# A change to a kernel

A Trainium2 kernel in Tile. Each change is traced through the code before it is run; then its result is given, and at the end why.

## The inputs

From the reference program:

~~~python
D_MODEL = 2048
BATCH = 1
SEQ = 128
DEPTH = 1
DEC_BATCH = 1
DEC_SEQ = 256
PAST_LEN = 128
GRID_W = 64
GLA_HEADS = 4
GLA_DK = 128
GLA_DV = 256
GLA_KEY_WIDTH = GLA_HEADS * GLA_DK
GLA_VAL_WIDTH = GLA_HEADS * GLA_DV
GLA_RANK = 16
GLA_TAU = 16.0
FOURIER_GROUPS = 4
FOURIER_GROUP_DIM = 256
FOURIER_WIDTH = FOURIER_GROUPS * FOURIER_GROUP_DIM
IN_COLS = 2 * GLA_KEY_WIDTH + 2 * GLA_VAL_WIDTH + 2 * GLA_RANK + FOURIER_WIDTH
FFN_HIDDEN = ((8 * D_MODEL + 3 * 256 - 1) // (3 * 256)) * 256
N_MOD = 6
EPS = 1e-6
kernel_name = "hybrid_gla_fnet_diffusion_step"
_drawn_inputs = setup_inputs
def setup_inputs(seed: int = 0) -> dict:
    key = jax.random.key(seed)
    ks = jax.random.split(key, 32)
    f32 = jnp.float32
    nrm = lambda i, shape, s: (jax.random.normal(ks[i], shape, f32) * s)
    gain = lambda i, shape: 1.0 + 0.05 * jax.random.normal(ks[i], shape, f32)
    st_shape = (DEC_BATCH, DEPTH, GLA_HEADS, GLA_DK, GLA_DV)
    return {
        'x_prompt': nrm(0, (BATCH, SEQ, D_MODEL), 1.0),
        'x_sample': nrm(1, (DEC_BATCH, DEC_SEQ, D_MODEL), 1.0),
        'state_gla_fwd': nrm(2, st_shape, 1.0),
        'state_gla_bwd': nrm(3, st_shape, 1.0),
        'c': nrm(4, (DEC_BATCH, D_MODEL), 1.0),
        'c_ctx': nrm(5, (D_MODEL,), 1.0),
        'w_ada': nrm(6, (DEPTH, D_MODEL, N_MOD * D_MODEL), D_MODEL ** -0.5),
        'b_ada': nrm(7, (DEPTH, N_MOD * D_MODEL), 0.02),
        'norm_pre_mix': gain(8, (DEPTH, D_MODEL)),
        'norm_post_mix': gain(9, (DEPTH, D_MODEL)),
        'norm_pre_ffn': gain(10, (DEPTH, D_MODEL)),
        'norm_post_ffn': gain(11, (DEPTH, D_MODEL)),
        'w_in': nrm(12, (DEPTH, D_MODEL, IN_COLS), D_MODEL ** -0.5),
        'w_a2_fwd': nrm(13, (DEPTH, GLA_RANK, GLA_KEY_WIDTH), GLA_RANK ** -0.5),
        'b_a_fwd': nrm(14, (DEPTH, GLA_KEY_WIDTH), 0.1),
        'w_a2_bwd': nrm(15, (DEPTH, GLA_RANK, GLA_KEY_WIDTH), GLA_RANK ** -0.5),
        'b_a_bwd': nrm(16, (DEPTH, GLA_KEY_WIDTH), 0.1),
        'gla_out_norm': gain(17, (DEPTH, GLA_HEADS, GLA_DV)),
        'w_br_gla': nrm(18, (DEPTH, GLA_VAL_WIDTH, D_MODEL), GLA_VAL_WIDTH ** -0.5),
        'w_br_four': nrm(19, (DEPTH, FOURIER_WIDTH, D_MODEL), FOURIER_WIDTH ** -0.5),
        'w_gate': nrm(20, (DEPTH, D_MODEL, 2 * D_MODEL), D_MODEL ** -0.5),
        'b_gate': nrm(21, (DEPTH, 2 * D_MODEL), 0.02),
        'w_out': nrm(22, (DEPTH, D_MODEL, D_MODEL), D_MODEL ** -0.5),
        'w_ffn_gate': nrm(23, (DEPTH, D_MODEL, FFN_HIDDEN), D_MODEL ** -0.5),
        'w_ffn_up': nrm(24, (DEPTH, D_MODEL, FFN_HIDDEN), D_MODEL ** -0.5),
        'w_ffn_down': nrm(25, (DEPTH, FFN_HIDDEN, D_MODEL), FFN_HIDDEN ** -0.5),
    }
def setup_inputs(seed=0):
    import zlib
    import numpy as np
    out = dict(_drawn_inputs(seed))
    spreads = {}
    factors = {'state_gla_fwd': 6.813, 'state_gla_bwd': 6.951, 'gla_out_norm': 3.031, 'b_gate': 8.0}
    for name, (base, spread) in spreads.items():
        noise = np.random.default_rng([zlib.crc32(name.encode()), seed]).standard_normal(out[name].shape)
        drawn = base * np.exp(spread * noise) if base else spread * noise
        out[name] = __import__('jax').numpy.asarray(drawn.astype(out[name].dtype))
    for name, factor in factors.items():
        out[name] = (out[name] * factor).astype(out[name].dtype)
    return out
~~~

## The kernel

This version passes the check below. Parts that the changes do not touch are left out, as marked.

~~~python
import math
from contextlib import ExitStack
import numpy as np
import concourse.bass as bass
import concourse.tile as tile
from concourse import mybir
from concourse._compat import with_exitstack
from concourse.masks import make_identity
F32 = mybir.dt.float32
F32R = mybir.dt.float32r
U32 = mybir.dt.uint32
U16 = mybir.dt.uint16
AF = mybir.ActivationFunctionType
ALU = mybir.AluOpType
PSUM = bass.MemoryType.PSUM
DRAM = bass.MemoryType.DRAM
ENG = mybir.EngineType
P = 128
D = 2048
KT = D // P
TC = 128
TL = 256
T = TC + TL
CH = 64
NH = 4
# ... lines 26 to 33 left out
G = 1024
# ... lines 35 to 42 left out
HC, HL = TC // 2 + 1, TL // 2 + 1
HT = HC + HL
HO = TC // 2 - 1 + TL // 2 - 1
C_CR = C_SEL3 + 96
D_CE, D_CS = 0, 129
D_CB = D_CS + 128
# ... lines 49 to 51 left out
D_SB = D_SA + HL
ND = D_SB + HC
NC = C_CR + ND
def _constants():
# ... lines 56 to 58 left out
    same = (j // CH) == (i // CH)
# ... lines 60 to 81 left out
    d[:, D_CS : D_CS + 128] = cs
# ... lines 83 to 89 left out
    d[:, D_TA + HC : D_TA + HT] = pt[TL][0][:P]
    d[0, D_TB + HC : D_TB + HT] = pt[TL][0][P]
    d[1 : 1 + HC, D_TB : D_TB + HC] = pt[TC][0][:HC]
    d[: HL - 2, D_SA : D_SA + HL] = pt[TL][1][1 : HL - 1]
    d[: HC - 2, D_SB : D_SB + HC] = pt[TC][1][1 : HC - 1]
    return c
@with_exitstack
def tile_step(ctx: ExitStack, tc: tile.TileContext, a, o):
    nc = tc.nc
    PE, ACT, DVE, POOL, SP = nc.tensor, nc.scalar, nc.vector, nc.gpsimd, nc.sync
    ctx.enter_context(nc.allow_non_contiguous_dma(reason="small column loads"))
    const = ctx.enter_context(tc.tile_pool(name="const", bufs=1))
    actp = ctx.enter_context(tc.tile_pool(name="actp", bufs=1))
    wp = ctx.enter_context(tc.tile_pool(name="wp", bufs=4))
    dram = ctx.enter_context(tc.tile_pool(name="dram", bufs=1, space=DRAM))
# ... lines 105 to 108 left out
    POOL.memset(eps_t, EPS)
    POOL.memset(ones, 1.0)
# ... lines 111 to 120 left out
    selr = const.tile([P, 64], F32, name="selr")
    tmp1 = const.tile([P, 1], F32, name="tmp1")
    ctx.enter_context(tc.manual_schedule(engines={ENG.PE, ENG.Activation, ENG.DVE, ENG.Pool}))
    segs = ((0, TC, 0), (TC, T, 1))
    def alloc_A():
        return tuple(actp.tile([P, KT, T], F32R, tag=f"A_{n}", name=f"A_{n}") for n in ("hi", "lo"))
    def alloc_r(t, name):
        return tuple(actp.tile([P, 8, T], F32R, tag=f"{t}_{n}", name=f"{name}_{n}") for n in ("hi", "lo"))
    def halves(t):
        tl = [actp.tile([P, 8, T], F32, tag=f"{t}_{n}", name=f"{t}{n}") for n in ("hi", "lo")]
        return lambda k: tl[k // 8][:, k % 8, :], tl
    def two(w, i):
        return [w[i, 0], w[i, 1]]
    srcs = [a["w_v"][k] for k in range(KT)]
    QK = (4, 5, 6, 7, 2, 3)
    GF, FO0 = 22, 24
    for i in QK:
        srcs += two(a["w_in"], i)
    kinds = {}
    for i in range(32):
        srcs += two(a["w_gate"], i)
        if i >= FO0:
            g, kh = divmod(i - FO0, 2)
            for n in range(2):
                kinds[len(srcs)] = f"p{n}"
# ... lines 146 to 152 stand in the diff
        mix_order.append(("a", i))
        if i % 2 == 0 and n_b < KT:
            mix_order.append(("b", n_b))
            n_b += 1
    for b, i in mix_order:
        if b == "o":
            srcs += two(a["w_in"], 8 + i)
        elif b == "b":
            kinds[len(srcs)] = "fold"
            srcs.append(a["w_br_four"][i])
        else:
            srcs.append(a["w_br_gla"][i])
    for i in range(KT):
        srcs += two(a["w_out"], i)
    HEAD = 3
    ffn_order = [(kind, 0, j) for j in range(FC) for kind in "gu"]
    def down_src(c, n, kh):
        return a["w_d"][c, 2 * n : 2 * n + 2, :, 512 * kh : 512 * kh + 512].rearrange("i p x -> p i x")
    first = [two(a["w_" + kind], j) for kind, _, j in ffn_order[:HEAD]]
    srcs += [f[g] for g in range(2) for f in first]
    for kind, _, j in ffn_order[HEAD:]:
        srcs += two(a["w_" + kind], j)
    srcs = iter(enumerate(srcs))
    raws, ready = [], []
    def load(raw=None):
        n, src = next(srcs, (0, None))
        if src is not None:
            kind = kinds.get(n)
            if kind == "p0":
                raw = fold_in[0].tile([P, G], F32, tag="rp0", name="rp0")
            elif raw is None:
                raw = wp.tile([P, G], F32, tag="raw", name="raw", bufs=2)
# ... lines 185 to 187 left out
    def fold(raw):
        ws = fold_in[0].tile([P, 2, 4, P], F32, tag="ws", name="ws")
        w = raw.rearrange("p (g i c) -> p i g c", g=4, i=2)
        DVE.tensor_add(ws[:, 0], w[:, 0], w[:, 1])
        DVE.tensor_sub(ws[:, 1], w[:, 1], w[:, 0])
        return ws.rearrange("p i g c -> p (i g c)")
    half_done = []
    def split(at=None, eng=DVE, hold=False, defer=None):
        if raws:
            raw, kind = raws.pop(0)
            if kind == "p0":
                first_of.append(raw)
                return
            if kind == "p1":
                r0 = first_of.pop()
                ws = fold_in[0].tile([P, G], F32, tag="ws", name="ws")
                DVE.tensor_add(ws, r0, raw)
                DVE.tensor_sub(r0, r0, raw)
                for x in (ws, r0):
# ... lines 207 to 217 left out
            def rest():
                ACT.copy(hi, raw)
# ... lines 220 to 229 left out
    def push(at=None, eng=DVE, hold=False):
# ... lines 231 to 238 left out
    def step(side):
        if side is not None:
            next(side, None)
    def gemm(dst, w, x, kts, n=P, n0=0, k0=0, first=True, last=True):
        for k in range(kts):
            for j, (wi, xi) in enumerate(((0, 0), (0, 1), (1, 0))):
# ... lines 245 to 248 left out
    def proj(pool, x, dst, side=None):
        p = pool.tile([P, T], F32, tag="mm", name="pmm")
        for g in range(2):
# ... lines 252 to 254 left out
            step(side)
    def paced(gen, rate):
        due = 0.0
        while True:
            due += rate[0]
            while due >= 1.0:
                due -= 1.0
                if next(gen, 1) is not None:
                    return
            yield
    def split_act(hi, lo, src):
        ACT.copy(hi, src)
        DVE.tensor_sub(lo, src, hi.bitcast(F32))
    def tok_sum(dst, *src):
        for t in range(3):
            for n, s in enumerate(src):
# ... lines 271 to 278 left out
        ACT.activation(dst, src, AF.Sqrt, bias=eps_t[:, 0:1], scale=scale)
        DVE.reciprocal(dst, dst)
    def rows(pool, dst, r, bufs=2):
# ... lines 282 to 284 left out
        PE.matmul(dst, ones, dg, start=True, stop=True)
    hf_d = dram.tile([P, KT, T], F32, name="hf_d")
    hT = alloc_A()
    psm = ctx.enter_context(tc.tile_pool(name="psm", bufs=3, space=PSUM))
    pss = ctx.enter_context(tc.tile_pool(name="pss", bufs=5, space=PSUM))
    with ExitStack() as s:
        pa = s.enter_context(tc.tile_pool(name="pa", bufs=1))
        spad = pa.tile([P, KT, 32], F32, name="spad")
        POOL.memset(spad, 0.0)
        pb = s.enter_context(tc.tile_pool(name="pb", bufs=2))
        slabs = {}
        def load_slab(kb):
            slabs[kb] = [pb.tile([P, KT // 2, 256], F32, tag="slab", name="slab", bufs=5) for _ in range(2)]
            for n, sl in enumerate(slabs[kb]):
# ... lines 299 to 304 left out
        def split_w(kb, defer):
# ... lines 306 to 308 left out
            if kb == 0:
                ACT.copy(hi, raw)
            split(defer=defer)
            if kb:
                ACT.copy(hi, raw)
            defer.append(lambda: DVE.tensor_sub(lo, raw, hi.bitcast(F32)))
            return take(), (hi, lo)
        xn, xnt = halves("C")
        for q in range(4):
            SP.dma_start(
                xnt[q // 2][:, 4 * (q % 2) : 4 * (q % 2) + 4, :], a["xT"][:, 4 * q : 4 * q + 4, :],
            )
        load_slab(0)
        SP.dma_start(cols, a["b_ada"])
        SP.dma_start(norms, a["norms"])
        cst = pa.tile([P, 2], F32, name="cstA")
        SP.dma_start(cst, a["consts"][:, C_SELS : C_SELS + 2])
        load_w(0)
        load_slab(1)
        load_w(1)
        wlr = pa.tile([P, KT, 32], F32, name="wlr")
        def load_later():
            SP.dma_start(wlr, a["w_lr"])
            SP.dma_start(coef[:, 0:2], a["consts"][:, C_COEF : C_COEF + 2])
            SP.dma_start(bgate, a["b_gate"])
            SP.dma_start(gnorm, a["gnorm"])
            SP.dma_start(selr, a["consts"][:, C_SELR : C_SELR + 64])
        def fold_h(kb):
            f, h = xn(kb), scr[:, kb % 8, :]
            for n, (e0, e1, c0, c1) in enumerate(((1, 128, TC + 1, T - 1), (HL + 1, HT - 1, 1, TC - 1))):
                m = e1 - e0
                up, down = h[:, c0 : c0 + m], h[:, c1 : c1 - m : -1]
                DVE.tensor_add(f[:, e0:e1], up, down)
                o0 = HT + n * (HL - 2)
                DVE.tensor_sub(f[:, o0 : o0 + m], up, down)
# ... lines 344 to 350 stand in the diff
        pgm = pss.tile([P, 512], F32, tag="side", name="pgm")
        pgv, pmod = pgm[:, 0:256], pgm[:, 256:264]
        px = pss.tile([P, T], F32, tag="side", name="px")
        def gemv(kb, ks=range(KT)):
            slab = slabs[kb]
            for k in ks:
                q = 32 * (k % 4)
                PE.matmul(
                    pgv[q : q + 32, :], spad[:, k, :], slab[k // (KT // 2)][:, k % (KT // 2), :],
                    start=k < 4, stop=k >= KT - 4,
                )
        def passes(w):
            return ((0, w[0]), (0, w[1]), (1, w[0]))
        def vprod(kb, w, parts, ts=range(3)):
            js = passes(w)
            tg = [(t, g) for t in ts for g in range(2)]
            if kb < KT - 1:
                order = [(j, t, g) for j in parts for t, g in tg]
            else:
                order = [(j, t, g) for t, g in tg for j in parts]
            for j, t, g in order:
                x_, w_ = js[j]
                PE.matmul(
                    pv[2 * t + g], hT[x_][:, kb, t * P : (t + 1) * P], w_[:, g * 512 : (g + 1) * 512],
                    start=kb == 0 and j == 0, stop=kb == KT - 1 and j == 2,
                )
        xacc = [pa.tile([P, T], F32, name=f"xacc{u}") for u in range(XU)]
        lracc = pa.tile([P, T], F32, name="lracc")
        def flush(acc, first, dst=None):
            if first:
                DVE.tensor_copy(acc, px)
            else:
                DVE.tensor_add(dst if dst is not None else acc, acc, px)
        def xprod(u, kb, w):
            def mm():
                for j, (x_, w_) in enumerate(passes(w)):
                    PE.matmul(px, w_[:, u * P : (u + 1) * P], hT[x_][:, kb, :], start=j == 0, stop=j == 2)
            return mm, lambda dst=None: flush(xacc[u], kb == 0, dst)
        def lrprod(kb):
            def mm():
                for q in range(4):
                    PE.matmul(
                        px[32 * q : 32 * q + 32, :], wlr[:, kb + q, :], scr[:, (kb + q) % 8, :], start=True, stop=True,
# ... lines 394 to 404 left out
        warm(px, spad, 11)
        for t in range(3):
            for n, q in enumerate(qs):
                PE.matmul(
                    px[:, t * P : t * P + 64], q[:, t * P : (t + 1) * P], ones[:, 0:64], start=n == 0, stop=n == 1,
                )
        gemv(0, range(KT // 2))
        DVE.tensor_scalar_mul(msx, px[:, 0:T:P], 1.0 / D)
# ... lines 413 to 418 left out
        ACT.copy(ev, pgv)
        for t in range(3):
            PE.matmul(px[:, t * P : (t + 1) * P], r0[:, t : t + 1].to_broadcast([P, P]), ident, start=True, stop=True)
        rstd = pa.tile([P, T], F32, name="rstdA")
        prev = None
        for kb in range(KT):
# ... lines 425 to 447 left out
            DVE.tensor_mul(xr, xn(kb), rstd if kb else px)
# ... lines 449 to 451 left out
            if kb:
                ev = pb.tile([P, 256], F32, tag="ev", name="ev")
                ACT.copy(ev, pgv)
# ... lines 455 to 485 left out
            else:
                ACT.copy(rstd, px)
# ... lines 488 to 503 left out
        qk = actp.tile([P, 8, T], F32, tag="C_hi", name="qk")
# ... lines 505 to 521 left out
    adap = ctx.enter_context(tc.tile_pool(name="adap", bufs=1))
    def ada_rest(todo):
        for m in todo:
            for half in range(2):
                acc = adap.tile([P, 2, 1024], F32, tag="adacc", name="adacc")
                for k in range(KT):
                    w = adap.tile([P, 1024], F32, tag="adaw", name="adaw", bufs=2)
# ... lines 529 to 538 left out
                pr = pss.tile([P, 256], F32, tag="side", name="pr")
# ... lines 540 to 546 left out
                ACT.copy(ev, pr)
                yield
                pt = pss.tile([P, 2, P], F32, tag="side", name="ptm")
# ... lines 550 to 555 left out
                bc = lambda v: v[:, 8 * half : 8 * half + 8].unsqueeze(2).to_broadcast([P, 8, 2])
# ... lines 557 to 564 left out
    rate = [1.0]
    ada_gen = ada_rest((2, 3, 4))
    ada = paced(ada_gen, rate)
    mid = ctx.enter_context(ExitStack())
    pk = mid.enter_context(tc.tile_pool(name="pk", bufs=1))
    wnr = pk.tile([P, 8, KT], F32, name="wnr")
    def gate_unit(i, side):
        def dst(p):
            g = pk.tile([P, T], F32, tag="gz", name="gz", bufs=2)
            ACT.activation(g, p, AF.Identity, bias=bgate[:, i : i + 1])
            SP.dma_start(gates_d[i], g)
        proj(psm, hT, dst, side)
    with ExitStack() as s:
        pg = s.enter_context(tc.tile_pool(name="pg", bufs=1))
        cg = actp.tile([P, 8 * T], F32R, tag="C_lo", name="cg")
        tri, a2, lr = cg[:, 0:512], cg[0:98, 768:1792], cg[0:98, 7 * T : 8 * T]
        part = pg.tile([P, 512], F32R, name="a2part")
        raw3 = [pg.tile([P, 768], F32, tag=t, name="raw3") for t in ("la", "lah", "lal")]
        SP.dma_start(raw3[0][:, 0:640], a["consts"][:, 0:640])
        SP.dma_start(raw3[0][:, 640:736], a["consts"][:, C_SEL3 : C_SEL3 + 96])
        for c in range(2):
            src = a["a2"][:, 512 * c : 512 * c + 512]
            for n in range(3):
                SP.dma_start(raw3[1 + c][32 * n : 32 * n + 32, 0:512], src[0:32])
            SP.dma_start(raw3[1 + c][96:98, 0:512], src[32:33].to_broadcast([2, 512]))
        mask = pg.tile([P, 2, CH], U32, name="mask")
        ss = pg.tile([P, 3, 4], F32, name="ss")
        def hf(c):
# ... lines 593 to 598 stand in the diff
                split_act(*out, src)
                return out
            def mm3(dst, w, x, first, last):
                for j, (wi, xi) in enumerate(((0, 0), (0, 1), (1, 0))):
                    PE.matmul(dst, w[wi], x[xi], start=first and j == 0, stop=last and j == 2)
            for h in range(NH):
                vh = [[v[:, t, h * DV : (h + 1) * DV] for v in vr] for t in range(3)]
                kr = pss.tile([P, 3, P], F32, tag="side", name="kr")
                for t in range(3):
                    PE.transpose(kr[:, t, :], kT[:, h, t * P : (t + 1) * P], ident)
                krs = pg.tile([P, 3, P], F32, tag="krs", name="krs")
# ... lines 610 to 615 stand in the diff
                    SP.dma_start(s0[d], a["s0"][d, h])
                if h == 0:
                    yield
                qin, kin, kcr, kout, dec = [], [], [], [], []
                z = [pss.tile([P, n, 2, P], F32, tag="side", name="z") for n in (2, 1)]
                for t in range(3):
                    PE.matmul(
                        z[t // 2][:, t % 2], lr[:, t * P : (t + 1) * P], a2[:, h * 2 * P : (h + 1) * 2 * P],
                        start=True, stop=True,
                    )
                yield
                la = pg.tile([P, 3, 2, P], F32, tag="la", name="la")
                lap = [la[:, 0:2], la[:, 2:3]]
                for n in range(2):
                    ACT.activation(lap[n], z[n], AF.Abs)
                ACT.activation(la, la, AF.Exp, scale=-1.0)
                ACT.activation(la, la, AF.Ln, bias=1.0)
                for n in range(2):
                    DVE.scalar_tensor_tensor(lap[n], z[n], 0.0, lap[n], op0=ALU.min, op1=ALU.subtract)
                lah, lal = (pg.tile([P, 3, 2, P], F32R, tag=t, name=t) for t in ("lah", "lal"))
                split_act(lah, lal, la)
                yield
                if h == 0:
                    yield
                    yield
                for d in range(2):
                    bT = pss.tile([P, T], F32, tag="side", name="bT")
                    for t in range(3):
                        for j, l in enumerate((lah, lal)):
# ... lines 645 to 648 left out
                    sx = pss.tile([P, 2, P], F32, tag="side", name="sx")
                    for j, l in enumerate((lah, lal)):
# ... lines 651 to 666 left out
                    DVE.tensor_mul(kc, chunks(ki)[:, :, d, :], tot.to_broadcast([P, 3, CH]))
# ... lines 668 to 670 left out
                    DVE.tensor_mul(dc, eb[:, e0 : e0 + 1], eb[:, e1 : e1 + 1])
                    qin.append(qi)
                    kin.append(ki)
                    kcr.append(kc)
                    kout.append(ko)
                    dec.append((tot, dc))
                    yield
                ats = []
                for d in range(2):
                    ats.append(pss.tile([P, 3, CH], F32, tag="side", name="at"))
                    for c in range(6):
                        cs = slice(c * CH, (c + 1) * CH)
                        PE.matmul(ats[d][hf(c), c // 2, :], kin[d][:, cs], qin[d][:, cs], start=True, stop=True)
                cr = pss.tile([P, 3, CH], F32, tag="side", name="cr")
                for t in range(3):
                    for d in range(2):
                        c = 2 * t + 1 - d
                        PE.matmul(
                            cr[hf(d), t, :], kcr[d][:, t, :], qin[d][:, c * CH : (c + 1) * CH], start=True, stop=True,
                        )
                for c in range(2):
                    DVE.copy_predicated(
                        att[hf(c), :, c * CH : (c + 1) * CH],
                        mask[hf(c), 0:1, :].to_broadcast([CH, 3, CH]), ats[0][hf(c)],
                    )
# ... lines 696 to 701 stand in the diff
                    DVE.tensor_add(v, v, am[hf(c)])
                for d in range(2):
                    ACT.copy(att[hf(d), :, (1 - d) * CH : (2 - d) * CH], cr[hf(d)])
                for d in range(2):
                    q2 = chunks(qin[d])[:, 1:3, 1 - d, :]
                    DVE.tensor_mul(q2, q2, dec[d][0][:, 1:3, :].to_broadcast([P, 2, CH]))
                yield
                kp = [split2((f"koh{d}", f"kol{d}"), kout[d]) for d in range(2)]
                apt = pg.tile([P, 2, 3, P], F32R, tag="la", name="ap")
                ap = [apt[:, 0], apt[:, 1]]
                split_act(*ap, att)
                yield
                qpt = [pg.tile([P, 2, 3, P], F32R, tag=t, name="qp") for t in ("lah", "lal")]
                qp = [[q[:, d] for q in qpt] for d in range(2)]
                for d in range(2):
                    split_act(*qp[d], qin[d].rearrange("p (t i) -> p t i", t=3))
                sp = [split2((f"s0h{d}", f"s0l{d}"), s0[d]) for d in range(2)]
                S = {}
                for d in range(2):
                    for n in range(2):
                        t = n * (1 + d)
                        dl = pss.tile([P, DV], F32, tag="side", name="dl")
                        mm3(dl, [k[:, n, :] for k in kp[d]], vh[t], True, True)
                        new = pg.tile([P, 1, DV], F32, tag=f"S{d}{n}", name="S")
                        if n == 0:
                            ACT.copy(new[:, 0, :], dl)
# ... lines 728 to 734 left out
                for t in range(3):
                    po = pss.tile([P, DV], F32, tag="side", name="po")
# ... lines 737 to 741 left out
                    ACT.copy(on(t, h), po.rearrange("p (a b) -> p a b", a=2))
# ... lines 743 to 748 left out
            for t in range(3):
                for h in range(NH):
                    z = on(t, h)
                    ACT.mul(z, z, rs[:, t, h : h + 1])
        def keep(t, i):
            return lambda p: ACT.copy(t[:, i, :], p)
        proj(psm, hT, keep(qk, QK[0]), ada)
        plr = pss.tile([P, T], F32, tag="side", name="plr")
        PE.matmul(plr[0:96, :], raw3[0][:, 640:736], qk[:, 7, :], start=True, stop=True)
        ACT.copy(lr[0:96], plr[0:96, :])
        DVE.tensor_sub(lr[64:96], plr[64:96, :], lr[64:96].bitcast(F32))
        POOL.memset(lr[96:98].bitcast(F32), 1.0)
        DVE.tensor_copy(tri, raw3[0][:, 0:512])
        DVE.tensor_copy(mask, raw3[0][:, C_MASK : C_MASK + 2 * CH].rearrange("p (a b) -> p a b", a=2))
        for c in range(2):
            dst = a2.rearrange("p (h d j) -> p d h j", d=2, j=P)[:, c]
            raw, up = (x.rearrange("p (h j) -> p h j", j=P) for x in (raw3[1 + c][0:98, 0:512], part[0:98]))
            ACT.copy(up, raw)
            DVE.tensor_scalar_mul(dst, up.bitcast(F32), coef[0:98, 1:2])
            DVE.scalar_tensor_tensor(dst, raw, coef[0:98, 0:1], dst.bitcast(F32), op0=ALU.mult, op1=ALU.add)
        gl = gla()
        def side():
            while True:
                next(gl, None)
                next(ada, None)
                yield
        sd = side()
        rate[0] = 1.0
# ... lines 777 to 785 stand in the diff
    four_d = dram.tile([KT, P, T], F32, name="four_d")
    with ExitStack() as s:
        pf_ = s.enter_context(tc.tile_pool(name="pdft", bufs=1))
        pw = 448
        cd = pf_.tile([P, ND], F32, name="cd")
        SP.dma_start(cd, a["consts"][:, C_CR:NC])
        d2 = pf_.tile([P, 2 * pw], F32R, name="d2")
        nyq = pf_.tile([P, 2, P], F32, name="nyq")
        POOL.memset(nyq, 0.0)
        bn = pf_.tile([P, HT], F32, name="bn")
        sx = s.enter_context(ExitStack())
        pxe = sx.enter_context(tc.tile_pool(name="pxe", bufs=1))
        fold_in.append(pxe)
        fx = actp.tile([P, 2, 4, T], F32, tag="C_lo", name="fx")
        def fetch(b):
            SP.dma_start(fx[:, b % 2], hf_d[:, 4 * b : 4 * b + 4, :])
        fetch(0)
        fetch(1)
        xe = pxe.tile([P, KT, 2, HT], F32R, name="xe")
        xo = alloc_r("B", "xo")
        wn4 = pxe.tile([P, G], F32, tag="ws", name="wn4")[:, 0 : 32 * KT].rearrange("p (k c) -> p k c", c=32)
        POOL.memset(wn4, 0.0)
        w01 = wnr.rearrange("p (g i) k -> p i k g", i=2)
        DVE.tensor_sub(wn4[:, :, 0:4], w01[:, 0], w01[:, 1])
        bnp = pss.tile([P, HT], F32, tag="side", name="bnp")
        def parts_of(b):
# ... lines 812 to 822 left out
        def folding():
            for b in range(4):
                parts_of(b)
                if b == 3:
                    ACT.copy(bn, bnp)
# ... lines 828 to 832 left out
                next(ada, None)
                yield
        sd = side()
        rate[0] = 0.5
        for i in range(GF, FO0):
            gate_unit(i, sd)
        cl = actp.tile([P, 6 * pw + HT], F32R, tag="C_lo", name="edT")
        pairs = [x[:, n * pw : n * pw + 2 * HT] for x, k in ((cl, 6), (d2, 2)) for n in range(k)]
        eT, dT = pairs[:4], pairs[4:]
        pnr = cl[:, 6 * pw :]
        fs = {}
        done = [0]
        def dft():
            def even(dst, stat):
                PE.matmul(dst, stat(0, P), cd[:, D_TA : D_TA + HT], start=True, stop=False)
                PE.matmul(dst, stat(1, HC + 1), cd[0 : HC + 1, D_TB : D_TB + HT], start=False, stop=True)
            def odd(dst, stat):
                for k, m, c0, o0, o1 in ((0, HL - 2, D_SA, HC, HT), (1, HC - 2, D_SB, 0, HC)):
                    PE.matmul(dst[:, o0:o1], stat(k, m), cd[0:m, c0 : c0 + o1 - o0], start=True, stop=True)
            for g in range(4):
                while done[0] < g + 1:
                    yield
                fe, fd = fs[g]
                xc = [pf_.tile([P, 2, 2, P], F32, tag=f"xc{m}", name="xc") for m in range(2)]
                px = pss.tile([P, 2, 129], F32, tag="side", name="px")
                cb = D_CB + 129 * g
# ... lines 859 to 870 stand in the diff
                for m, (x, part) in enumerate(((eT, even), (dT, odd))):
                    pp = pss.tile([P, HT], F32, tag="side", name="pp")
                    part(pp, lambda k, n: rot[m][0:n, k, off : off + P])
                    split_act(x[g][:, 0:HT], x[g][:, HT:], pp)
                yield
            pn = pss.tile([P, HT], F32, tag="side", name="pn")
            even(pn, lambda k, n: nyq[0:n, k, :])
            ACT.copy(pnr, pn)
            DVE.tensor_sub(pnr[64:96], pn[64:96], pnr[64:96].bitcast(F32))
            yield
        df = dft()
        def side():
            while True:
                next(df, None)
                next(ada, None)
# ... lines 886 to 891 stand in the diff
            if kh == 0:
                pfo = [psm.tile([P, 2 * n], F32, tag="mm", name="pfo") for n in (HT, HO)]
                fs[g] = [pf_.tile([P, n], F32, tag=f"fs{j}", name="fs") for j, n in enumerate((HT, HO))]
            for j, n in enumerate((HT, HO)):
                w, p = grab(), pfo[j]
                for k in range(8):
                    x = xo[kh][:, k, :] if j else xe[:, 8 * kh + k].rearrange("p a c -> p (a c)")
                    c = slice(k * P, (k + 1) * P)
                    PE.matmul(p, w[0][:, c], x[:, 0 : 2 * n], start=kh == k == 0, stop=False)
                    PE.matmul(p[:, 0:n], w[1][:, c], x[:, 0:n], start=False, stop=kh == 1 and k == 7)
                if kh:
# ... lines 903 to 910 stand in the diff
        fold_in.append(pc)
        wn = pc.tile([P, D], F32R, name="wn")
        oT = alloc_r("B", "o")
        def nyq_weights():
            n = D // 2
            for h in range(2):
                wr = pc.tile([P, n], F32, tag="ws", name="wr")
                POOL.memset(wr, 0.0)
                for g in range(4):
                    src = a["w_br_four"][8 * h : 8 * h + 8, 32 * g : 32 * g + 1, (2 * g + 1) * P : (2 * g + 2) * P]
                    SP.dma_start(
                        wr[g : g + 65 : 32, :].rearrange("p (i c) -> p i c", c=P),
                        src.rearrange("i p c -> p i c").to_broadcast([3, 8, P]),
                    )
                    if g % 2:
                        yield
                w = wn[:, n * h : n * h + n]
                ACT.copy(w, wr)
                DVE.tensor_sub(w[32:64], wr[32:64], w[32:64].bitcast(F32))
                yield
        nw = nyq_weights()
        gates, raw_gates = {}, []
        gorder = iter([u for u in mix_order if u[0] != "o"])
        def gate_of():
            u = next(gorder, None)
            if u is not None:
                b, i = u
                g = pc.tile([P, T], F32, tag="gate", name="gate", bufs=4)
                SP.dma_start(g, gates_d[i + (16 if b == "b" else 0)])
                y = None
                if b == "a":
                    y = pc.tile([P, T], F32, tag="yb", name="yb", bufs=4)
                    SP.dma_start(y, four_d[i])
                gates[u] = g, y
                raw_gates.append(g)
# ... lines 946 to 948 left out
        def gcol(p, i):
            pt = pss.tile([P, T], F32, tag="side", name="pt")
            for t in range(3):
                PE.transpose(pt[:, t * P : (t + 1) * P], on(t, i // 2)[:, i % 2, :], ident)
            g = pc.tile([P, T], F32, tag="gs", name="gs")
# ... lines 954 to 956 left out
        def four(i):
            w = grab(hold=True)
            d = pc.tile([P, 2, HT], F32, tag="fd", name="fd")
            y = pc.tile([P, T], F32, tag="yb", name="y", bufs=4)
            for m, x in enumerate((eT, dT)):
                pf = (pss if m else psm).tile([P, 512], F32, tag="side" if m else "mm", name="pf")
                for k in range(4):
                    c = slice(512 * m + k * P, 512 * m + (k + 1) * P)
                    PE.matmul(pf[:, 0 : 2 * HT], w[0][:, c], x[k], start=k == 0, stop=False)
                    PE.matmul(pf[:, 0:HT], w[1][:, c], x[k][:, 0:HT], start=False, stop=m == 1 and k == 3)
                if m == 0:
                    PE.matmul(pf[:, 0:HT], wn[0:96, i * P : (i + 1) * P], pnr[0:96], start=False, stop=True)
                ACT.copy(d[:, m], pf[:, HT : 2 * HT])
                DVE.tensor_add(d[:, m], d[:, m], pf[:, 0:HT])
            g, _ = gates.pop(("b", i))
            for lo, n, base in ((0, TC, 0), (TC, TL, HC)):
                h = n // 2
                DVE.tensor_add(y[:, lo : lo + h], d[:, 0, base : base + h], d[:, 1, base : base + h])
                DVE.tensor_sub(
                    y[:, lo + h : lo + n], d[:, 0, base + h : base : -1], d[:, 1, base + h : base : -1],
                )
            DVE.tensor_mul(y, y, g)
            SP.dma_start(four_d[i], y)
            settle()
        def side():
            while True:
                next(df, None)
                for _ in range(2):
                    next(nw, None)
                next(ada, None)
                yield
        sd = side()
# ... lines 989 to 999 stand in the diff
            if b == "b":
                four(i)
            else:
                if mT is None:
                    mT = alloc_A()
                p = psm.tile([P, T], F32, tag="mm", name="pmm")
                gemm(p, grab(hold=True), oT, 8)
                g, y = gates.pop((b, i))
                DVE.tensor_mul(g, g, p)
                DVE.tensor_add(y, y, g)
                settle()
                if late:
                    split_act(*late.pop())
                late.append((mT[0][:, i, :], mT[1][:, i, :], y))
                step(sd)
            gate_of()
        split_act(*late.pop())
    mid.close()
    mg32, _ = halves("B")
    x1, x1t = halves("C")
    with ExitStack() as s:
        pe = s.enter_context(tc.tile_pool(name="pe", bufs=2))
        hid_of = lambda: tuple(
            pe.tile([P, FC, T], F32R, tag=f"hid_{n}", name=f"hid_{n}", bufs=1) for n in ("hi", "lo")
        )
# ... lines 1025 to 1029 left out
                x1t[q // 2][:, 4 * (q % 2) : 4 * (q % 2) + 4, :], a["xT"][:, 4 * q : 4 * q + 4, :],
            )
        ACT.activation(tmp1, eps_t, AF.Sqrt)
        qs = [pd.tile([P, T], F32, tag=f"qs{n}", name="qs", bufs=1) for n in range(3)]
        def add_sq(total, src, first):
            sq = total if first else pd.tile([P, T], F32, tag="sq", name="sq")
            ACT.activation(sq, src, AF.Square)
            return None if first else sq
        def wout(p, i):
            sq0 = add_sq(qs[0], p, i == 0)
            for lo, hi, c in segs:
                ACT.mul(mg32(i)[:, lo:hi], p[:, lo:hi], mods[:, 2, i, c : c + 1])
            sq2 = add_sq(qs[2], mg32(i), i == 0)
            if i == 0:
                DVE.tensor_mul(qs[1], mg32(i), x1(i))
            else:
                DVE.tensor_add(qs[0], qs[0], sq0)
                pr = pd.tile([P, T], F32, tag="pr", name="pr")
                DVE.tensor_mul(pr, mg32(i), x1(i))
                DVE.tensor_add(qs[1], qs[1], pr)
                DVE.tensor_add(qs[2], qs[2], sq2)
        def wout_last(p, i):
            sq0, sq2 = (pd.tile([P, T], F32, tag="sq", name="sq") for _ in range(2))
            pr = pd.tile([P, T], F32, tag="pr", name="pr")
            ACT.activation(sq0, p, AF.Square)
            for lo, hi, c in segs:
# ... lines 1056 to 1062 stand in the diff
        for i in range(KT):
            p = psm.tile([P, T], F32, tag="mm", name="pmm")
            for g in range(2):
                n = 2 * i + g - 2 * KT
                if n < -6:
                    w = grab()
                else:
                    w = take()
                    if raw2 is None:
                        raw2 = adap.tile([P, 2, G], F32, tag="adacc", name="raw2")
                    if n <= -4:
                        load(raw2[:, n % 2, :])
                    if n <= -5:
                        load()
                    split()
                    if -4 <= n <= -2:
                        split(spare_h.get(n, spare_w))
                    if n >= -4:
                        load()
                    if n == -4:
                        load(raw2[:, 1, :])
                gemm(p, w, mT, 8, k0=8 * g, first=g == 0, last=g == 1)
                if g:
                    if i < KT - 1:
                        wout(p, i)
                    else:
                        last3 = wout_last(p, i)
                step(ada)
            if i == KT - 4:
                for _ in ada_gen:
                    pass
        E0, S0, S12 = (pss.tile([P, 2, 3, 64], F32, tag="side", name="pst") for _ in range(3))
        def wide_sum(dst, *src):
            for t in range(3):
                for n, x in enumerate(src):
# ... lines 1098 to 1102 left out
        prow, prow2 = (pss.tile([P, T], F32, tag="side", name="prow") for _ in range(2))
        def rows2(dst, n):
            for t in range(3):
                PE.matmul(
                    dst[:, t * P : (t + 1) * P], r[:, n, t : t + 1].to_broadcast([P, P]), ident, start=True, stop=True,
# ... lines 1108 to 1132 left out
        def res_a(k):
            (POOL if k else DVE).tensor_add(x1(k), t1s.pop(k), x1(k))
        hp.insert(0, pss.tile([P, T], F32, tag="side", name="pmm"))
# ... lines 1136 to 1145 left out
        zt = [pss.tile([P, T], F32, tag="side", name="z") for _ in range(2)]
# ... lines 1147 to 1150 left out
        def res_b(k):
# ... lines 1152 to 1160 left out
            else:
# ... lines 1162 to 1167 left out
                ACT.copy(h2[0][:, k, :], z)
# ... lines 1169 to 1179 left out
        for k in range(KT + 1):
# ... lines 1181 to 1197 left out
            if k in (9, 12):
                split(None, POOL)
# ... lines 1200 to 1206 left out
        slots = [t[:, n, :] for t, k in (
            (actp.tile([P, 3, G], F32, tag="C_hi", name="u012"), 3), (actp.tile([P, 3, G], F32, tag="C_lo", name="u345"), 3),
            (adap.tile([P, 2, G], F32, tag="adacc", name="u67"), 2),
        ) for n in range(k)]
# ... lines 1211 to 1236 left out
        def left_sums():
# ... lines 1238 to 1242 left out
            def parts(dst, src):
                return [lambda: ACT.copy(dst[0], src), lambda: sub(dst[1], src, f(dst[0]))]
# ... lines 1245 to 1283 left out
        for _, src in srcs:
# ... lines 1285 to 1308 left out
                    e[3] = wp.tile([P, G], F32, tag="raw", name="raw", bufs=2)
                else:
                    e[3] = pf.tile([P, G], F32, tag="raw", name="raw")
# ... lines 1312 to 1329 left out
        def split_next():
# ... lines 1331 to 1338 left out
            ACT.copy(hi, src)
# ... lines 1340 to 1367 left out
        def ada_last():
            m = 5
            acc, wt = (adap.tile([P, 2, 512], F32, tag="adaw", name=n, bufs=2) for n in ("acc5", "w5"))
            for q in range(4):
# ... lines 1372 to 1394 left out
                ACT.copy(ev, pr)
# ... lines 1396 to 1399 left out
                bc = lambda v: v[:, 4 * q : 4 * q + 4].unsqueeze(2).to_broadcast([P, 4, 2])
# ... lines 1401 to 1422 left out
        def products(w, todo, by_tile=False):
            order = [(x, y) for x in ((0, 1),) for y in todo] if by_tile else [((0,), y) for y in todo] + [((1,), y) for y in todo]
            for ws, (dst, stat, mov, first, last, *more) in order:
                for w_ in ws:
                    for m in range(2):
                        for x_ in range(2 - w_):
                            PE.matmul(
                                dst, stat[x_][m], mov(w[w_], m),
                                start=first and w_ == m == x_ == 0, stop=last and w_ == m == 1,
                                skip_group_check=any(more),
# ... lines 1433 to 1440 left out
        pgu = [pss.tile([P, 512], F32, tag="side", name="pgu") for _ in range(5)]
# ... lines 1442 to 1453 left out
        def evict(c, kind):
# ... lines 1455 to 1457 left out
            if kind == "A":
                now.extend([lambda: ACT.copy(sq, B["Q"]), lambda: ACT.copy(s1, B["X"])])
            elif kind == "B":
                now.append(lambda: ACT.copy(s5, B["Z"]))
            elif kind == "C":
                now.append(lambda: silu(g0, B["Q"]))
            elif kind == "E":
                now.append(lambda: ACT.copy(e2, B["X"]))
# ... lines 1466 to 1475 left out
        def turn_hid(dst, t, pool, tag):
# ... lines 1477 to 1481 left out
            pend.extend([lambda: ACT.copy(hi, pt), lambda: DVE.tensor_sub(lo, pt, hi.bitcast(F32))])
            return pt
        Q_DMA = ACT
        def apart(src, mid, dst):
            def op():
                ACT.copy(
# ... lines 1488 to 1491 left out
        def together(src, dst):
            return lambda: ACT.copy(
                dst.bitcast(U16).rearrange("p (x h) -> p h x", h=2), src.bitcast(U16).rearrange("p (h x) -> p h x", h=2),
            )
        def hid_parts(t, src):
            hi, lo = (x[:, :, t * P : (t + 1) * P] for x in hid)
            src = src.rearrange("p (j c) -> p j c", j=FC)
            return [lambda: ACT.copy(hi, src), lambda: DVE.tensor_sub(lo, src, hi.bitcast(F32))]
        def hid_sums(h1, h2):
            r, (hi, lo) = dt["raw"], dt["S"]
            add, sub = DVE.tensor_add, DVE.tensor_sub
            return [
                lambda: add(r[:, 0], h2[:, 0:2], h2[:, 2:4]), lambda: sub(r[:, 1], r[:, 0], h1[:, 0:2]),
                lambda: sub(r[:, 2], h1[:, 2:4], r[:, 1]), lambda: sub(r[:, 3], h1[:, 0:2], h2[:, 0:2]),
                lambda: ACT.copy(hi, r),
# ... lines 1507 to 1510 left out
        def Hd(t, kh):
            return [[x[:, 2 * kh + m, t * P : (t + 1) * P] for m in range(2)] for x in hid]
# ... lines 1513 to 1525 left out
        def to_sums(k, p, c):
            u = dt["out"][turn[0] % 4]
            turn[0] += 1
            ACT.copy(u, p)
            if c == 0:
                SP.dma_start(sums_d[k], u)
            else:
                POOL.dma_start(sums_d[k], u, accum_op=ALU.add)
            d_live[0] -= 1
        def sums_back():
            psums.append(actp.tile([P, 6, 512], F32, tag="B_hi", name="psums"))
            w = [adap.tile([P, 2, 512], F32, tag="adaw", name="back", bufs=2) for _ in range(2)]
            at = dict(q2=unit(0, 0), q3=unit(0, 1), p2=unit(1, 0), p3=unit(1, 1), p4=unit(2, 0), p5=unit(2, 1))
            at.update({k: w[n // 2][:, n % 2, :] for n, k in enumerate(("q1", "p1", "p6", "p7"))})
# ... lines 1540 to 1555 left out
        def add_last(t, n, p, done):
            DVE.tensor_add(unit(t, n), unit(t, n), p)
            ACT.activation(ep[0], unit(t, n), AF.Square, accum_out=ssq[:, t, done : done + 1])
# ... lines 1559 to 1561 left out
        rate[0] = 1.0
        ada = paced(ada_last(), rate)
        ada_at = (('B0', 'B2', 'E0', 'E2', 'F0', 'G1', 'G3', 'H0'), ('A2', 'B0', 'B2', 'E0', 'E2', 'F0', 'G3', 'H1'))
        pd_tiles, hid_last, x1b, done = None, None, None, 0
        d_bank, late_w = {}, []
        for kind, c, i in steps:
# ... lines 1568 to 1575 left out
            if last_c and done >= 2:
# ... lines 1577 to 1581 left out
            if kind == "D":
                w = grab2()
                n, kh = i // 2, i % 2
                if kh == 0:
                    while pend:
                        pend.pop(0)()
                    pool, tag = (pss, "side") if done % 2 or (c, n) == (NFC - 2, 3) else (psm, "mm")
# ... lines 1589 to 1592 left out
                todo = [
                    (pd_tiles[t], [[x[:, 2 * kh + m, t * P : (t + 1) * P] for m in range(2)] for x in h], mov_d, kh == 0, kh == 1)
# ... lines 1595 to 1597 left out
                if kh == 1:
# ... lines 1599 to 1604 left out
                    else:
                        for t in range(3):
                            pend.append(lambda t=t, n=n, p=pd_tiles[t], d=done: add_last(t, n, p, d))
                        if done == 1:
                            pend.append(lambda: DVE.tensor_add(r3, ssq[:, :, 0], ssq[:, :, 1]))
                        done += 1
# ... lines 1611 to 1632 left out
            else:
# ... lines 1634 to 1692 left out
                if (kind == "A" and i < 2) if turned[0] else c < LAST and kind + str(i) in ada_at[c > 1]:
                    step(ada)
# ... lines 1695 to 1702 left out
        bk = [pss.tile([P, 512], F32, tag="side", name="bk") for _ in range(5)]
# ... lines 1704 to 1706 left out
        def block(t, g, fill=()):
            n, kh = d_order[2 + g // 2], g % 2
            stat = [[x[:, 2 * kh + m, t * P : (t + 1) * P] for m in range(2)] for x in hid_last]
            products(late_w[g], [(bk[sums_at[t][g // 2]], stat, mov_d, kh == 0, kh == 1)])
            if kh:
# ... lines 1712 to 1736 left out
        def residual(t, n, on_act=False, later=False):
# ... lines 1738 to 1750 left out
            if on_act:
                POOL.tensor_add(x, x, tmp)
# ... lines 1753 to 1787 left out
def kernel(**inputs):
# ... lines 1789 to 1806 left out
    wi = x["w_in"][0]
# ... lines 1808 to 1812 left out
    d["w_in"] = _tiles(np.concatenate([wi[:, :1024], wi[:, 2048:3072], fo], 1))
# ... lines 1814 to 1839 left out
    for n, shape in (("yT", (P, KT, T)), ("s", (2, NH, DK, DV))):
# ... lines 1841 to 1851 left out
~~~

## The check

Each version is built for the chip and then run in the instruction-level simulator with its race detector on. The run must end, and the outputs must be finite and agree with the reference within bounds. A version can fail by a data race, a semaphore race, a deadlock, NaN or inf, wrong values, a read of memory that it has not written, or a refusal by the build. The simulator fills memory that was never written with NaN and refuses most reads of bytes that still belong to an earlier tile. Tile gives a tile its slot at its first write; tiles of one tag take their slots in the order in which the code first writes them, while other ready work may be reordered; a deadlock over slots is found when the kernel is built.

## Change 1, to the kernel above

~~~diff
--- before.py
+++ after.py
@@ -146,7 +146,7 @@
                 srcs.append(a["w_in"][16 + 2 * g + n, kh])
     mix_order, n_b = [], 0
     for i in range(8):
-        k = (0, 0, 1, 2, 2, 2, 1, 2)[i]
+        k = (0, 1, 1, 2, 1, 2, 1, 2)[i]
         mix_order += [("o", i)] + [("b", n_b + j) for j in range(k)]
         n_b += k
     for i in range(KT):
@@ -344,7 +344,7 @@
             ACT.copy(f[:, 0:HL:P], h[:, TC : TC + P + 1 : P])
             ACT.copy(f[:, HL : HT : HC - 1], h[:, 0:HC : HC - 1])
         def keep_h(q):
-            SP.dma_start(hf_d[:, 8 * q : 8 * q + 8, :], xnt[q])
+            (ACT if q else SP).dma_start(hf_d[:, 8 * q : 8 * q + 8, :], xnt[q])
         scr = actp.tile([P, 8, T], F32, tag="B_lo", name="scr")
         pv = [psm.tile([P, 512], F32, tag="mm", name="pv") for _ in range(3)]
         pv += [pss.tile([P, 512], F32, tag="side", name="pv") for _ in range(3)]
@@ -593,6 +593,9 @@
             return slice(64 * (c % 2), 64 * (c % 2) + 64)
         def chunks(x):
             return x.rearrange("p (t c i) -> p t c i", t=3, c=2)
+        def column(n):
+            src = a["w_in"][16 + n // 2, n % 2].rearrange("p (k c) -> p k c", c=P)[:, :, 0]
+            POOL.dma_start(wnr[:, n // 2, 8 * (n % 2) : 8 * (n % 2) + 8], src)
         def gla():
             def split2(tags, src):
                 out = [pg.tile([P, src.shape[1], src.shape[2]], F32R, tag=t, name="part") for t in tags]
@@ -610,6 +613,9 @@
                 ACT.copy(krs, kr)
                 att = pg.tile([P, 3, P], F32, tag="att", name="att")
                 POOL.memset(att, 0.0)
+                if h:
+                    column(4 * h - 2)
+                    column(4 * h - 1)
                 s0 = []
                 for d in range(2):
                     s0.append(pg.tile([P, 1, DV], F32, tag=f"s0{d}", name="s0"))
@@ -696,6 +702,11 @@
                 yield
                 am = pg.tile([P, 3, CH], F32, tag="am", name="am")
                 POOL.memset(am, 0.0)
+                column(4 * h)
+                column(4 * h + 1)
+                if h == NH - 1:
+                    column(14)
+                    column(15)
                 DVE.copy_predicated(am, mask[:, 1:2, :].to_broadcast([P, 3, CH]), ats[1])
                 for c in range(2):
                     v = att[hf(c), :, c * CH : (c + 1) * CH]
@@ -777,9 +788,6 @@
         for i in QK[1:]:
             proj(psm, hT, keep(qk, i), sd)
         for i in range(GF):
-            if i < 16:
-                src = a["w_in"][16 + i // 2, i % 2].rearrange("p (k c) -> p k c", c=P)[:, :, 0]
-                SP.dma_start(wnr[:, i // 2, 8 * (i % 2) : 8 * (i % 2) + 8], src)
             gate_unit(i, sd)
         for _ in gl:
             pass
@@ -859,12 +867,14 @@
                 for t, (p0, m) in enumerate(((0, P), (P, HC + 1))):
                     PE.matmul(px[0:m, t], fe[:, p0 : p0 + m], cd[:, D_CE : D_CE + 129], start=True, stop=False)
                     PE.matmul(px[0:m, t], bn[:, p0 : p0 + m], cd[:, cb : cb + 129], start=False, stop=True)
+                py = pss.tile([P, 2, P], F32, tag="side", name="py")
+                for t, (p0, m) in enumerate(((0, HL - 2), (HL - 2, HC - 2))):
+                    PE.matmul(py[0:m, t], fd[:, p0 : p0 + m], cd[:, D_CS : D_CS + P], start=True, stop=True)
+                for t, m in enumerate((P, HC + 1)):
                     ACT.copy(xc[0][0:m, t], px[0:m, t, 0:P].unsqueeze(1).to_broadcast([m, 2, P]))
                     ACT.copy(nyq[0:m, t, g : g + 65 : 32], px[0:m, t, P : P + 1].to_broadcast([m, 3]))
-                px = pss.tile([P, 2, P], F32, tag="side", name="px")
-                for t, (p0, m) in enumerate(((0, HL - 2), (HL - 2, HC - 2))):
-                    PE.matmul(px[0:m, t], fd[:, p0 : p0 + m], cd[:, D_CS : D_CS + P], start=True, stop=True)
-                    ACT.copy(xc[1][0:m, t], px[0:m, t].unsqueeze(1).to_broadcast([m, 2, P]))
+                for t, m in enumerate((HL - 2, HC - 2)):
+                    ACT.copy(xc[1][0:m, t], py[0:m, t].unsqueeze(1).to_broadcast([m, 2, P]))
                 yield
                 off = (P - 32 * g) % P
                 rot = [x.rearrange("p t r c -> p t (r c)") for x in xc]
@@ -886,6 +896,7 @@
                 yield
         sd = side()
         rate[0] = 1.0
+        more = paced(ada_gen, [0.5])
         for i in range(FO0, 32):
             gate_unit(i, sd)
             g, kh = divmod(i - FO0, 2)
@@ -903,8 +914,9 @@
                     f = fs[g][j]
                     ACT.copy(f, p[:, n : 2 * n])
                     DVE.tensor_add(f, f, p[:, 0:n])
-            if kh:
-                done[0] = g + 1
+                    if j:
+                        done[0] = g + 1
+                step(more)
         sx.close()
         fold_in.clear()
         pc = s.enter_context(tc.tile_pool(name="pc", bufs=1))
@@ -989,11 +1001,11 @@
         mT, late = None, []
         for b, i in mix_order:
             if b == "o":
-                rate[0] = 0.75
-                if i == 2:
+                rate[0] = 1.0 if i < 2 else 0.25
+                if i == 1:
                     gate_of()
                 proj(psm, hT, lambda p: gcol(p, i), sd)
-                if i == 2:
+                if i == 1:
                     gate_of()
                 rate[0] = 0.0
                 continue
@@ -1056,7 +1068,7 @@
                 ACT.mul(mg32(i)[:, lo:hi], p[:, lo:hi], mods[:, 2, i, c : c + 1])
             ACT.activation(sq2, mg32(i), AF.Square)
             return sq0, pr, sq2
-        rate[0] = 0.7
+        rate[0] = 0.77
         spare_h = {-4: ((pe, "hid_hi", 1), (pe, "hid_lo", 1)), -2: ((pe, "S0", 1), (pe, "S1", 1))}
         spare_w = ((adap, "adaw", 2), (adap, "adaw", 2))
         raw2 = None
~~~

### Trace

1. The hunks, in order.
 - `mix_order`: the counts of "b" units after each "o" change from `(0,0,1,2,2,2,1,2)` to `(0,1,1,2,1,2,1,2)`. This moves "fold" entries in `srcs`, and the calls of `four`.
 - `keep_h`: the second half store to `hf_d` goes to the ACT queue.
 - `column(n)`: new helper, a POOL DMA into `wnr`. It is called in `gla` at two places per head, and the SP loads in the `GF` loop go.
 - `dft`: a second tile `py` (pss, tag "side") replaces the second `px`. The matmuls come before the copies.
 - `more = paced(ada_gen, [0.5])`, stepped in the Fourier loop. `done[0]` is set inside the `j` loop.
 - Mix loop: rates change, and `gate_of` moves from `i == 2` to `i == 1`.
 - The w_out rate goes from 0.7 to 0.77.

2. `mix_order` totals. Old sum: 0+0+1+2+2+2+1+2 = 10. New sum: 0+1+1+2+1+2+1+2 = 10. The tail adds a "b" at i = 0, 2, 4, 6, 8, 10, giving 16. `srcs` and the mix loop read the same list, so sources and uses stay paired. The first "b" now follows `o1` instead of `o2`, and the `gate_of` shift matches that.

3. Does `four(0)` find `eT`, `dT` and `pnr` written? `proj` ends each of its two g trips with `step(side)`. In the Fourier loop `done` becomes 1 after i = 25, so `df` runs group 0 in the two steps of i = 26, group 1 in i = 28 and group 2 in i = 30. Steps in 27, 29 and 31 only wait. After i = 31 `done` is 4. `o0` gives steps S1, S2: group 3, both parts. `o1` gives S3, the `pn` part that writes `pnr`, and S4, the end. All writes precede `four(0)` in program order.

4. Does `four(0)` find `wn`? Each step calls `next(nw)` twice. `nyq_weights` yields three times per h: after g = 1, after g = 3, and after the copy and subtract.
 - S1: memset of wr for h = 0 and all of its DMAs.
 - S2: `ACT.copy(w, wr)` and `DVE.tensor_sub(w[32:64], wr[32:64], ...)` for h = 0, then memset of wr for h = 1.
 - S3: the rest of h = 1, with its copy and subtract.
 So `wn` is whole after S3, in time for `four(0)`.

5. The same generator uses `pc.tile([P, n], F32, tag="ws", name="wr")`. `fold` uses `fold_in[0].tile([P, 2, 4, P], F32, tag="ws", name="ws")`, and `fold_in.append(pc)` makes that the same pool. Neither call gives `bufs`, and `pc` is opened with `bufs=1`. So wr0, wr1 and every fold `ws` share one slot. The question is when the fold of "b" 0 is issued relative to the wr tiles.
 Number the grabs: #1 and #2 are `o0`, #3 and #4 are `o1`, and #5 is "b" 0 (it was #7 before). In `proj` a step follows each grab's matmuls, so S1 lies between #1 and #2, S2 between #2 and #3, and S3 between #3 and #4. A split that runs d units ahead folds "b" 0 in grab #(5-d). Formerly this was #(7-d).

6. How large is d? The bodies of `push` and `grab` are left out, so the printed pipeline must give it.
 - At the end of w_out the same work is written out: `w = take()`, loads, `split()`, with extra splits into spare tiles at n = -4, -3, -2. With R units ready before each take, the spares receive units -3+R, -1+R and 1+R, counting the first FFN unit as 0. The plain splits from n = -4 receive -4+R, -2+R, R and R+2.
 - `HEAD = 3` makes exactly six head units. R = 3 fills them exactly: spares 0, 2, 4 and plain slots 1, 3, 5.
 - R = 3 also explains the spares: the current unit plus three ready ones fill `wp` with `bufs=4`. With R = 1 two slots of `wp` would be idle, and a w_out unit would sit in the borrowed `hid` tile.
 - The p0/p1 pairs agree. With a lag of three, grab a splits p1 and leaves b, even and odd ready beside a, which is four. At the last odd grab of i = 31 the ready units are o0's two and o1's first.
 So d = 3 is indicated, though not printed outright.

7. Old order with d = 3: "b" 0 is folded in grab #4, after S3, when both wr tiles have had their last readers issued. It just fits.
 New order with d = 3:
 - Grab #1 splits o1's second unit.
 - S1 issues `POOL.memset(wr, 0.0)`, so wr0 takes the only "ws" slot.
 - Grab #2 splits "b" 0 and issues `DVE.tensor_add(ws[:, 0], ...)`, the first write of the fold's `ws`. It needs wr0 released.
 - S2 issues wr0's readers: ACT.copy, then the DVE subtract.
 `manual_schedule` lists `ENG.DVE`, so DVE keeps code order. The fold add stands before the subtract on that engine. The add waits for the slot, and the slot waits for the subtract behind the add. That is a cycle.

8. Sensitivity to d. With d = 2 the fold falls in grab #3, between S2 and S3. wr1 then holds the slot, and its subtract is issued in S3 behind the fold add: the same cycle. Of the distances one to three, only d = 1 puts the fold in grab #4, after S3, and escapes. Whether `fold` runs directly inside `split` or in a deferred part stands in left-out lines. `hold` is seen only in `four` and in the "a" branch, not in the printed parts of `proj`.

9. `column`: h = 0 loads 0, 1. h = 1 loads 2, 3 and then 4, 5. h = 2 loads 6 to 9. h = 3 loads 10 to 13, then 14 and 15. All sixteen are loaded, the slices are disjoint, and `for _ in gl` drains the generator before `w01` reads `wnr`. The Trainium skill's DMA page allows plain DMAs from GpSimd. Strided elements cost descriptors, not correctness, and the 2048 elements per call are modest. Closed.

10. `keep_h`: an ACT-queue DMA between SBUF and DRAM is legal, and Tile orders the later `fetch` reads through `hf_d`. Closed.

11. `dft`: `px` and `py` are two of five "side" tiles, and both get their readers in the same trip before the yield. `px` [P, 2, 129] and `py` [P, 2, P] fit one bank each. Partition bounds m are as before. The two `py` matmuls are each complete groups. Closed.

12. `done[0] = g + 1` at j = 1 follows both writes of `fs[g]`. `more` and `ada` both advance `ada_gen`, but never from inside each other, and `paced` returns on exhaustion. The drain at `KT - 4` still ends it. The rates only move work. Closed, apart from left-out lines.

13. Weighing: no race or wrong value was found. The one fault met is the single "ws" slot: the first fold is pulled two grabs earlier, into the life of `wr`, against a fixed DVE order. It is certain for a split-ahead of two or three units, and the w_out tail points to three. The build's slot allocation would be expected to report a deadlock.

Verdict before the run: it deadlocks (chance of passing: 19 in 100).

### Result

The version deadlocked.

~~~text
DeadlockException: Deadlock detected!
Tile Chi_7639 (needed by I-7653, InstDMACopy from kernel.py::1041) is waiting for a slot of tag 'C_hi' of pool 'actp' (bufs=1); all of that tag's slots are held by qk_1394.
Tile Clo_7640 (needed by I-7655, InstDMACopy from kernel.py::1041) is waiting for a slot of tag 'C_lo' of pool 'actp' (bufs=1); all of that tag's slots are held by edT_4558.
Tile ws_5734 (needed by I-5735, InstTensorTensor from kernel.py::191) is waiting for a slot of tag 'ws' (without tag= or offset=, a tile's tag is its name) of pool 'pc' (bufs=1); all of that tag's slots are held by wr_5720.
Tile raw_5838 (needed by I-5839, InstDMACopy from kernel.py::185) is waiting for a slot of tag 'raw' (without tag= or offset=, a tile's tag is its name) of pool 'wp' (bufs=2); all of that tag's slots are held by raw_5730, raw_5795.
Tile adaw_5877 (needed by I-5878, InstDMACopy from kernel.py::529) is waiting for a slot of tag 'adaw' (without tag= or offset=, a tile's tag is its name) of pool 'adap' (bufs=2); all of that tag's slots are held by adaw_5788, adaw_5834.
Tile gate_6154 (needed by I-6155, InstDMACopy from kernel.py::951) is waiting for a slot of tag 'gate' (without tag= or offset=, a tile's tag is its name) of pool 'pc' (bufs=4); all of that tag's slots are held by gate_5792, gate_5881, gate_5924, gate_6037.
If the tiles on a line above must be live at the same time, raise bufs= for their tag or give some of them another tag.
  line 1854, in kernel: with _tile.TileContext(nc) as tc:
~~~

## Trying a fix

Steps 5 to 7 found this fault. Here ws_5734, needed by the fold's I-5735, waits for wr_5720 in pool pc with bufs=1; the other lines are likely consequences. The cure is a separate tag for wr, which keeps the new mix_order.

~~~diff
--- before.py
+++ after.py
@@ -927,5 +927,5 @@
             n = D // 2
             for h in range(2):
-                wr = pc.tile([P, n], F32, tag="ws", name="wr")
+                wr = pc.tile([P, n], F32, tag="nyqw", name="wr")
                 POOL.memset(wr, 0.0)
                 for g in range(4):
~~~

The fold then takes a slot that no wr tile holds, and wr1 follows readers of wr0 issued earlier in S2. The cost is 4096 bytes per partition. The printed tiles of pc come to about 31.8 KB with it, against about 33.0 KB for pxe, which is closed before pc opens, so space likely suffices. Tiles in left-out lines, or a fault hidden behind this stall, remain the risks. Chance of passing: 80 in 100.

The patched version passed the check.

The run confirms that the stall over the 'ws' slot is gone and that no second fault shows in the check; the patched version was not run on a chip. The patch cures the fault for the check and keeps every line of the change. It gives up 4096 bytes per partition of `pc`. That these fit beside the left-out lines was an estimate, which the build bears out. Another place is the `range(2)` that paces `nw`; it was not tried.

## Why change 1 failed

Tiles of one tag take its slot in code order, and `manual_schedule` keeps each listed engine in code order. With `bufs=1`, no reader of the old tile may therefore stand behind the first write of the next one on such an engine, or behind work that waits for that write. Here the fold's `DVE.tensor_add` into `ws` stood before the `DVE.tensor_sub` that reads `wr`, both on DVE. Before the change the first "b" came after `o2`, so its fold was issued, at the split-ahead distance of three that step 6 infers, in the fourth grab, after the readers of both `wr` tiles.

On a chip. The build stops while the instructions are being ordered, so no program exists and nothing reaches a chip.

The trace in hindsight. Steps 5 and 7 decided it, and they hold. One number is false: step 9 speaks of 2048 elements per call, but `wnr[:, n // 2, 8 * (n % 2) : 8 * (n % 2) + 8]` is 8 columns on 128 partitions, so each `column` call moves 1024; its conclusion stands. Step 6 inferred the split-ahead distance of three from the w_out tail, because `push` and `grab` are left out. The deadlock excludes one. The numbers in the message favour three over two: `ws_5734` comes before `gate_5792`, likely the first gate tile, which `gate_of` takes just before the third grab. The doubts closed in steps 9 to 12 are supported by the patched version, which keeps those edits and passed.

To carry over. When a change moves a tile's first write earlier, or a reader of its slot's holder later, list every tile that shares its tag and pool under other names. Where all slots of the tag are held, check that no reader of the tile whose slot must come free stands behind the new tile's first write on an in-order engine, or behind work that waits for that write.
